# A change to a kernel

A Trainium2 kernel in raw Bass. Each change is traced through the code before it is run; then its result is given, and at the end why.

## The inputs

From the reference program:

~~~python
D_MODEL = 1024
BATCH = 1
SEQ = 1024
DEPTH = 1
CHUNK = 64
HEAD_DIM = 64
A_Q_HEADS = 8
A_KV_HEADS = 2
A_GROUP = A_Q_HEADS // A_KV_HEADS
WINDOW = 128
WIN_CHUNKS = WINDOW // CHUNK
KEY_SPAN = WIN_CHUNKS * CHUNK
B_HEADS = 4
B_V_DIM = 2 * HEAD_DIM
Q_BLOCK = 128
D_FF = 4 * D_MODEL
PLE_DIM = 256
NUM_BUCKETS = 32
MAX_DISTANCE = 128
N_BIAS_HEADS = A_Q_HEADS + B_HEADS
A_Q_W = A_Q_HEADS * HEAD_DIM
A_KV_W = A_KV_HEADS * HEAD_DIM
B_QK_W = B_HEADS * 2 * HEAD_DIM
B_V_W = B_HEADS * B_V_DIM
IN_W = A_Q_W + 2 * A_KV_W + 2 * B_QK_W + B_V_W
MIX_W = A_Q_W + B_V_W
EPS = 1e-6
kernel_name = "hybrid_swa_sink_diffattn_block"
_drawn_inputs = setup_inputs
def setup_inputs(seed: int = 0) -> dict:
    key = jax.random.key(seed)
    ks = jax.random.split(key, 20)
    f32 = jnp.float32
    nrm = lambda k, shape, s: jax.random.normal(k, shape, f32) * s
    gain = lambda k, shape: 1.0 + 0.05 * jax.random.normal(k, shape, f32)
    return {
        "x": nrm(ks[0], (BATCH, SEQ, D_MODEL), 1.0),
        "p": nrm(ks[1], (DEPTH, BATCH, SEQ, PLE_DIM), 1.0),
        "attn_norm_g": gain(ks[2], (DEPTH, D_MODEL)),
        "w_in": nrm(ks[3], (DEPTH, D_MODEL, IN_W), D_MODEL ** -0.5),
        "rel_bias": nrm(ks[4], (NUM_BUCKETS, N_BIAS_HEADS), 0.5),
        "sinks": nrm(ks[5], (DEPTH, A_Q_HEADS), 1.0),
        "lam_q1": nrm(ks[6], (DEPTH, HEAD_DIM), 0.1),
        "lam_k1": nrm(ks[7], (DEPTH, HEAD_DIM), 0.1),
        "lam_q2": nrm(ks[8], (DEPTH, HEAD_DIM), 0.1),
        "lam_k2": nrm(ks[9], (DEPTH, HEAD_DIM), 0.1),
        "subln_g": gain(ks[10], (DEPTH, B_V_DIM)),
        "w_out": nrm(ks[11], (DEPTH, MIX_W, D_MODEL), MIX_W ** -0.5),
        "mlp_norm_g": gain(ks[12], (DEPTH, D_MODEL)),
        "w_up": nrm(ks[13], (DEPTH, D_MODEL, D_FF), D_MODEL ** -0.5),
        "w_down": nrm(ks[14], (DEPTH, D_FF, D_MODEL), D_FF ** -0.5),
        "ple_norm_g": gain(ks[15], (DEPTH, D_MODEL)),
        "w_ple_gate": nrm(ks[16], (DEPTH, D_MODEL, D_MODEL), D_MODEL ** -0.5),
        "w_ple_proj": nrm(ks[17], (DEPTH, PLE_DIM, D_MODEL), PLE_DIM ** -0.5),
        "final_norm_g": gain(ks[18], (D_MODEL,)),
    }
def setup_inputs(seed=0):
    import zlib
    import numpy as np
    out = dict(_drawn_inputs(seed))
    spreads = {}
    factors = {'sinks': 8.0, 'lam_q1': 104.816, 'lam_k2': 101.248, 'ple_norm_g': 23.09, 'lam_k1': 2.943}
    for name, (base, spread) in spreads.items():
        noise = np.random.default_rng([zlib.crc32(name.encode()), seed]).standard_normal(out[name].shape)
        drawn = base * np.exp(spread * noise) if base else spread * noise
        out[name] = __import__('jax').numpy.asarray(drawn.astype(out[name].dtype))
    for name, factor in factors.items():
        out[name] = (out[name] * factor).astype(out[name].dtype)
    return out
~~~

## The kernel

This version passes the check below. Parts that the changes do not touch are left out, as marked.

~~~python
from contextlib import ExitStack
import numpy as np
import concourse.bass as bass
from concourse import mybir
ALU = mybir.AluOpType
ACT = mybir.ActivationFunctionType
F32 = mybir.dt.float32
F32R = mybir.dt.float32r
AX_X = mybir.AxisListType.X
P = 128
T = 1024
D = 1024
DT = D // P
TT = T // P
HALF = T // 2
HD = 64
A_HEADS, B_HEADS = 8, 4
CHUNKS = 8
# ... lines 19 to 25 left out
N_SLOT = 2 * TT
# ... lines 27 to 34 left out
DONE0 = MLP0 - 2
ORDER = (0, 7, 1, 6, 2, 5, 3, 4)
B11, T1, T2, B22, T3, T4, B21 = range(7)
UP = (B11, T1, T2, B21, T3, B22, T4)
STREAMED = (B11, T1, B21, B22, T4)
# ... lines 40 to 75 left out
def pairs_of(c):
    y, x = (1, 0), (3, 2)
    for n in range(c + 1):
        a, third, b, d = (3, 0, 1, 2) if n == 0 else (y[0], y[1], x[0], x[1])
        x, y = (a, d), (third, b)
    return a, b, third, d
# ... lines 82 to 95 left out
def build(nc, x, p, attn_norm_g, w_in, rel_bias, sinks, lam_q1, lam_k1, lam_q2, lam_k2, subln_g, w_out,
          mlp_norm_g, w_up, w_down, ple_norm_g, w_gate, w_ple, final_norm_g, onehot, out):
    ctx = ExitStack()
    with ctx:
# ... lines 100 to 104 left out
        def at(name, shape, dtype, offset):
            return nc.alloc_sbuf_tensor_at(name, shape, dtype, offset=offset)
        def sem(name):
            return ctx.enter_context(nc.semaphore(name))
        KB_ = 1024
        a_u = area(64 * KB_)
        a_h = area(36 * KB_)
        a_z = area(68 * KB_)
        a_ring = area(24 * KB_)
        a_rstd = area(4 * KB_)
        a_acc = area(4 * KB_)
        a_sq = area(4 * KB_)
# ... lines 117 to 123 stand in the diff
        h = at("h", [P, DT * T], F32, a_h)
        k_b = [at(f"k_b{s}", [P, T], F32, a_h + 8 * s * KB_) for s in range(2)]
# ... lines 126 to 142 left out
        at_a = [at("at_a0", [P, T], F32, a_z + 52 * KB_), at("at_a1", [P, T], F32, a_z + 40 * KB_)]
        bias_a = at("bias_a", [P, A_HEADS * 256], F32, a_z + 60 * KB_)
        z_hi = at("z_hi", [P, DT * T], F32R, a_z)
# ... lines 146 to 153 stand in the diff
        p_raw = at("p_raw", [P, TT * PLE], F32, a_z + 52 * KB_)
        pw_raw = at("pw_raw", [P, 4 * P], F32, a_z + 60 * KB_)
        temp = [at("temp0", [P, T], F32, a_z + 64 * KB_), at("temp1", [P, T], F32, a_h + 32 * KB_)]
        y_out = at("y_out", [P, TT * D], F32, a_z)
        w_raw = at("w_raw", [P, 2 * D], F32, a_ring)
        raw_x = [at("raw_x0", [P, D], F32, a_acc), at("raw_x1", [P, D], F32, a_sq)]
# ... lines 160 to 170 left out
        def small(name, n, parts=P):
            return at(name, [parts, n], F32, area((4 * n + 31) // 32 * 32))
# ... lines 173 to 183 left out
        ssq, mean = small("ssq", 8), small("mean", 8)
        ssq_b = small("ssq_b", 16)
        rs8 = small("rs8", 8)
# ... lines 187 to 197 stand in the diff
            return bank((4, 6, 0, 2, 4, 6, 4, 6)[t], 2)
        def keys_b(k):
# ... lines 200 to 218 left out
        blk_done = sem("blk_done")
# ... lines 220 to 235 left out
        mean_ok, pow_ok = sem("mean_ok"), sem("pow_ok")
# ... lines 237 to 250 left out
        a_s, a_r, a_k, a_n, a_m = sem("a_s"), sem("a_r"), sem("a_k"), sem("a_n"), sem("a_m")
        a_e, a_d, a_rd, a_nr = sem("a_e"), sem("a_d"), sem("a_rd"), sem("a_nr")
        a_t, a_at, a_o = sem("a_t"), sem("a_at"), sem("a_o")
        a_hi, a_lo = sem("a_hi"), sem("a_lo")
        h_back, h_back2 = sem("h_back"), sem("h_back2")
# ... lines 256 to 262 stand in the diff
        raw_x_full = [sem("raw_x_full0"), sem("raw_x_full1")]
        up_copied, up_third, up_sum = sem("up_copied"), sem("up_third"), sem("up_sum")
        b11_hi, b21_hi, b12_ok, b22_hi = sem("b11_hi"), sem("b21_hi"), sem("b12_ok"), sem("b22_hi")
        sums_raw, sums_hi, sums_ready = sem("sums_raw"), sem("sums_hi"), sem("sums_ready")
        b11_lo, t_lo, b21_lo, b22_lo = sem("b11_lo"), sem("t_lo"), sem("b21_lo"), sem("b22_lo")
        lo_saved = [sem(f"lo_saved{n}") for n in range(len(STREAMED))]
# ... lines 269 to 286 left out
        def wait_taken(engine, name, half):
            engine.wait_ge(job_free[JOB_BANK[name, half]], JOB_TURN[name, half] + 1)
# ... lines 289 to 305 left out
        def up_product(c, n):
            return stage_block(2 * c, n)
# ... lines 308 to 311 left out
        def a22_slot(g):
            return (g // 2 + g) % 2
# ... lines 314 to 317 left out
        def up_hi_at(x):
            return (B11, B21, B22, T4, T1, T2, T3).index(x) * 2 * T
        def up_lo_at(c, x):
            if x in STREAMED:
                return stream(c, STREAMED.index(x)) % 2 * 2 * T
            return {T2: 2, T3: 3}[x] * 2 * T
        def down_bank(c, n, i):
            a, b, third, d = pairs_of(c)
            pair = ((a, d), (third, b))[n % 2][i // 2]
# ... lines 327 to 332 stand in the diff
        win_v, wout_v, wgate_v = kview(w_in), kview(w_out), kview(w_gate)
        wup_v, wdown_v, wple_v = kview(w_up), kview(w_down), kview(w_ple)
        wout_a = w_out.rearrange("(k p) n -> p k n", p=HD)
        @block.sync
        def _(sp):
            def raw(s):
# ... lines 339 to 377 left out
            for c in range(4):
                h0 = 4 * (c % 2) + 2 * (c // 2)
# ... lines 380 to 422 left out
            def load_part(dst, full, g, kk, cols):
                c = g // 2
                if g % 2 == 0:
                    src = wup_v[:, 4 * kk:4 * kk + 4, c * HALF + cols * 256:c * HALF + (cols + 1) * 256]
                    sp.dma_start(dst.rearrange("p (k m) -> p k m", m=256), src).then_inc(full, 32)
                else:
                    src = wdown_v[:, 4 * c + 2 * kk:4 * c + 2 * kk + 2, cols * HALF:(cols + 1) * HALF]
                    sp.dma_start(dst.rearrange("p (k m) -> p k m", m=HALF), src).then_inc(full, 32)
            def load_a11(g):
                load_part(w_raw[:, 0:D], raw_full[0], g, 0, 0)
            def load_a21(g):
                load_part(w_raw[:, D:2 * D], raw_full[1], g, 0, 1)
# ... lines 435 to 441 stand in the diff
                m = stream(c, i)
                sp.dma_start(up_lo[:, m % 2 * 2 * T:(m % 2 + 1) * 2 * T].bitcast(F32), lo_save[i]).then_inc(lo_in[m % 2], 16)
            for j in range(DT):
# ... lines 445 to 450 stand in the diff
                    sp.wait_ge(b11_lo, 4)
                    save_lo(0, up_lo[:, 0:2 * T])
            sp.wait_ge(lo_done, OUT1 + 7)
# ... lines 454 to 464 stand in the diff
                g = 2 * c
                if c:
                    sp.wait_ge(blk_done, up_product(c, 0) + 1 - DONE0)
                    load_lo(c, 2)
                sp.wait_ge(s_pool, 2 * g + 2)
                sp.wait_ge(s_dve, 2 * g + 2)
# ... lines 471 to 473 left out
                if c:
                    sp.wait_ge(blk_done, up_product(c, 1) + 1 - DONE0)
                    load_lo(c, 3)
                else:
# ... lines 478 to 483 stand in the diff
                sp.wait_ge(blk_done, up_product(c, 3) + 1 - DONE0)
                if c == 0:
                    sp.wait_ge(lo_saved[2], 16)
                    sp.wait_ge(lo_saved[4], 16)
                load_lo(c, 4)
                sp.wait_ge(lo_done, up_product(c, 6) + 1)
                load_a12(g + 1)
                sp.wait_ge(blk_done, up_product(c, 5) + 1 - DONE0)
                if c == 0:
                    for n in (0, 1, 3):
                        sp.wait_ge(lo_saved[n], 16)
# ... lines 495 to 535 left out
            for t in range(TT - 1):
# ... lines 537 to 540 left out
                sp.dma_start(out[0, t * P:(t + 1) * P, :], y_out[:, t * D:(t + 1) * D]).then_inc(y_out_sp, 16)
            sp.wait_ge(y_out_sp, 16 * (TT - 1))
        @block.gpsimd
        def _(pool):
            def split_lo(b, s):
                pool.wait_ge(hi_done, b + 1)
                nc.gpsimd.tensor_tensor(w_lo[:, s * D:(s + 1) * D], w_raw[:, s * D:(s + 1) * D],
                                        w_hi[:, s * D:(s + 1) * D].bitcast(F32), ALU.subtract).then_inc(lo_done, 1)
            nc.gpsimd.memset(ident[:, :], 0.0).then_inc(gpool, 1)
            pool.wait_ge(gpool, 1)
            nc.gpsimd.affine_select(out=ident[:, :], in_=ident[:, :], compare_op=ALU.not_equal, fill=1.0, base=0,
# ... lines 552 to 558 stand in the diff
                                        u_tokens(u_hi, t).bitcast(F32), ALU.subtract).then_inc(x_lo, 1)
            def root(n):
                pool.wait_ge(mean_ok, n)
                nc.gpsimd.tensor_tensor(rs8[:, :], mean[:, :], mhalf[:, :], ALU.pow).then_inc(pow_ok, 1)
# ... lines 563 to 620 left out
            slot = [w_raw[:, 0:D], w_raw[:, D:2 * D]]
            def raw_lo(b, raw):
                s = b % 2
                pool.wait_ge(hi_done, b + 1)
                nc.gpsimd.tensor_tensor(w_lo[:, s * D:(s + 1) * D], raw, w_hi[:, s * D:(s + 1) * D].bitcast(F32),
                                        ALU.subtract).then_inc(lo_done, 1)
            def sum_s2(g):
                pool.wait_ge(s_dve, 2 * g + 1)
                pool.wait_ge(lo_done, stage_block(g, 0) + 1)
                nc.gpsimd.tensor_tensor(slot[0], s_sum[:, :], slot[0], ALU.subtract).then_inc(s_pool, 1)
            def sum_s4(g):
# ... lines 632 to 638 stand in the diff
                    split_lo(OUT1 + j + 2, j % 2)
                elif j == DT - 2:
                    raw_lo(MLP0, slot[0])
# ... lines 642 to 645 left out
            def square(b, j, n, clears):
                pool.wait_ge(ps_free, DT + j + 1)
                pool.wait_ge(sq_ok, DT + n + clears)
                hj = h[:, bass.ds(j * T, T)]
                nc.gpsimd.tensor_tensor(sqt[:, :], hj, hj, ALU.mult).then_inc(sq_t, 1)
                pool.wait_ge(sq_t, DT + n + 1)
                nc.gpsimd.tensor_tensor(acc[:, :], acc[:, :], sqt[:, :], ALU.add).then_inc(sq_ok, 1)
# ... lines 653 to 662 stand in the diff
                    raw_lo(up_product(c, 1), s_sum[:, :])
                raw_lo(up_product(c, 2), slot[0])
                if c:
                    sum_s4(g)
                    raw_lo(up_product(c, 3), a12[:, :])
# ... lines 668 to 674 stand in the diff
                raw_lo(up_product(c, 6), a22[:, :])
                if c == CHUNKS - 1:
                    break
                g += 1
                a22, a12 = raw_x[a22_slot(g)], raw_x[1 - a22_slot(g)]
# ... lines 680 to 722 left out
        def _(act):
# ... lines 724 to 727 left out
            slot = [w_raw[:, 0:D], w_raw[:, D:2 * D]]
# ... lines 729 to 878 left out
            for v in range(N_SLOT):
                step_a(v)
            def gained_piece(x, i, j, half):
# ... lines 882 to 895 stand in the diff
            def first_hi(b, raw):
                s = b % 2
                act.wait_ge(job_done, block_end(b - 2))
                nc.scalar.copy(w_hi[:, s * D:(s + 1) * D], raw).then_inc(hi_done, 1)
            square_half(DT - 1)
            act.wait_ge(a_o, N_SLOT)
            act.wait_ge(sp_lo, 2 * B_HEADS)
            for i in range(4):
                gained_piece(B11, i, i, 0).then_inc(b11_hi, 1)
            early_hi(OUT1 + 2)
            for i in range(4):
                gained_piece(B21, i, i + 4, 0).then_inc(b21_hi, 1)
            for n, j in enumerate(OUT_ORDER):
                if n and n < DT - 2:
                    early_hi(OUT1 + n + 2)
                elif n == DT - 2:
                    act.wait_ge(raw_full[0], raw_count(0))
                    first_hi(MLP0, slot[0])
# ... lines 914 to 940 stand in the diff
                if c:
                    act.wait_ge(dn_free, 32 * (c - 1) + 30)
                    nc.scalar.copy(bank(2 * b, 2), bank(2 * a, 2)).then_inc(up_copied, 1)
                else:
                    nc.scalar.copy(bank(2 * a, 2), bank(2 * b, 2)).then_inc(up_copied, 1)
            def copy_third(c):
                _, _, third, _ = pairs_of(c)
                act.wait_ge(blk_done, up_product(c, 1) + 1 - DONE0)
                nc.scalar.copy(block_raw[RAW[T4]][:, :], bank(2 * third, 2)).then_inc(up_third, 1)
            for c in range(CHUNKS):
                g = 2 * c
                a22, a12 = a22_slot(g), 1 - a22_slot(g)
                last = c == CHUNKS - 1
                if c:
# ... lines 955 to 991 stand in the diff
                                     scale=g_col[:, 16 + e:17 + e]).then_inc(act_hi, 1)
            def square_tile(e):
                act.wait_ge(sq_ok, 2 * DT + 2 + e)
                nc.scalar.activation(sqt[:, :], h[:, e * T:(e + 1) * T], ACT.Square).then_inc(sq_t, 1)
# ... lines 996 to 1054 left out
        def _(pe):
# ... lines 1056 to 1325 left out
            def sums(n, bank_, squares, missing=0):
                pe.wait_ge(sq_ok, (DT + 1) * n + DT - missing)
# ... lines 1328 to 1332 left out
            def step(o, w0, s, xh, xl, first, last, onto=False):
                wh, wl = w_hi[:, s * D + w0:s * D + w0 + P], w_lo[:, s * D + w0:s * D + w0 + P]
                for m, (w, xx) in enumerate(((wh, xh), (wh, xl), (wl, xh))):
                    mm = nc.tensor.matmul(o, w, xx, start=(first and m == 0), stop=(last and m == 2),
                                          skip_group_check=onto)
# ... lines 1338 to 1343 stand in the diff
                    return
                i = STREAMED.index(x)
                m = stream(c, i)
# ... lines 1347 to 1353 stand in the diff
                o = (b if c == 0 else a, third, b, a, b, d, b)[n]
                s = up_product(c, n) % 2
                pe.wait_ge(lo_done, up_product(c, n) + 1)
# ... lines 1357 to 1370 left out
                if 1 in tiles:
                    mm.then_inc(blk_done, 1)
            def products(c, n):
                b = product(c, n)
                x = (B11, T1, T2, B22, T3, T4, B21)[n]
                xh, xl = block_hi[n % 3], block_lo[RAW[x] if n else B11_LO]
                pe.wait_ge(lo_done, b + 1)
# ... lines 1378 to 1384 stand in the diff
                        pe.wait_ge(dn_free, 32 * c + 16 + 2 * i + 2)
                    for kk in range(2):
                        mm = step(down_bank(c, n, i), kk * HALF + i * P, b % 2, xh[:, half_of(kk)], xl[:, half_of(kk)],
                                  n in (0, 1, 5, 6) and kk == 0, kk == 1, n in (2, 3, 4))
                    mm.then_inc(p_done if i < 3 else blk_done, 1)
            def last_tile(e, row, halves, kks=range(2)):
                b = product(CHUNKS - 1, e // 2)
                hi = ((block_hi[0], block_hi[2]), (block_lo[RAW[T1]], block_hi[1]))[row]
                lo = ((block_lo[B11_LO], block_lo[B12_RAW]), (block_lo[RAW[B21]], block_lo[RAW[B22]]))[row]
                for half in halves:
                    for kk in kks:
                        k = 2 * row + kk
                        mm = step(bank(2 * (e % 4) + half), k * 2 * P + e % 2 * P, b % 2, hi[half][:, half_of(kk)],
                                  lo[half][:, half_of(kk)], k == 0, k == 3)
                return mm
# ... lines 1400 to 1405 stand in the diff
                        spread(2, 4)
                        up_products(c, n, range(1, 2))
                    else:
                        up_products(c, n)
                if c < CHUNKS - 1:
                    for n in range(7):
                        products(c, n)
# ... lines 1413 to 1419 stand in the diff
            for e in range(2):
                last_tile(e, 1, range(1)).then_inc(blk_done if e else p_done, 1)
            for e in range(2, DT):
# ... lines 1423 to 1429 stand in the diff
                last_tile(e, 1, range(2)).then_inc(blk_done if e % 2 else p_done, 1)
# ... lines 1431 to 1501 left out
        def _(dve):
# ... lines 1503 to 1623 left out
            def lo_a(v):
                j0 = 2 * (v % 2)
                hi, lo = u_tokens(u_hi, v // 2, j0, j0 + 2), u_tokens(u_lo, v // 2, j0, j0 + 2)
# ... lines 1627 to 1741 left out
            def gained_lo(j, g0, n):
                dve.wait_ge(act_hi, n + 1)
                nc.vector.scalar_tensor_tensor(out=z_lo[:, bass.ds(j * T, T)], in0=h[:, bass.ds(j * T, T)],
                                               scalar=g_col[:, bass.ds(g0 + j, 1)],
                                               in1=z_hi[:, bass.ds(j * T, T)].bitcast(F32), op0=ALU.mult,
                                               op1=ALU.subtract).then_inc(act_ok, 1)
# ... lines 1748 to 1752 left out
            def gained_rest(x, i, j, half, out_at, hi_ok, n, out_ok):
                o = up_hi_at(x) + i * HALF
                dve.wait_ge(hi_ok, n)
                nc.vector.scalar_tensor_tensor(out=up_lo[:, out_at:out_at + HALF],
# ... lines 1757 to 1789 stand in the diff
                dve.wait_ge(raw_full[1], raw_count(g))
                dve.wait_ge(raw_x_full[x], 32 * (g + 1))
                if g:
                    dve.wait_ge(lo_done, stage_block(g - 1, 5 if g % 2 else 3) + 1)
                nc.vector.tensor_tensor(s_sum[:, :], w_raw[:, D:2 * D], raw_x[x][:, :], ALU.add).then_inc(s_dve, 1)
            def sum_s3(g):
                dve.wait_ge(s_pool, 2 * g + 1)
                dve.wait_ge(s_dve, 2 * g + 1)
                nc.vector.tensor_tensor(w_raw[:, D:2 * D], raw_x[a22_slot(g)][:, :], w_raw[:, 0:D],
                                        ALU.subtract).then_inc(s_dve, 1)
            take_out(DT - 1, 0)
            for i in range(4):
# ... lines 1802 to 1814 stand in the diff
                                               scalar=g_col[:, bass.ds(g0 + j, 1)],
                                               in1=z_hi[:, bass.ds(j * T, T)].bitcast(F32), op0=ALU.mult,
                                               op1=ALU.subtract).then_inc(act_ok, 1)
            def first_blocks():
                dve.wait_ge(blk_done, up_product(0, 0) + 1 - DONE0)
                dve.wait_ge(lo_saved[0], 16)
                for i in range(4):
                    gained_rest(B21, i, i + 4, 0, i * HALF, b21_hi, i + 1, b21_lo)
                dve.wait_ge(blk_done, up_product(0, 1) + 1 - DONE0)
                dve.wait_ge(lo_saved[1], 16)
                for i in range(4):
                    gained_rest(B22, i, i + 4, 1, 2 * T + i * HALF, b22_hi, i + 1, b22_lo)
            def plus_third(c, to, n):
                a, b, third, d = pairs_of(c)
                dve.wait_ge(blk_done, up_product(c, n) + 1 - DONE0)
                dve.wait_ge(up_third, c + 1)
                if c:
                    dve.wait_ge(dn_free, 32 * c)
# ... lines 1833 to 1857 stand in the diff
                    if i < 3:
                        dve.wait_ge(p_done, 21 * c + 3 * n + i + 1)
                    else:
                        dve.wait_ge(blk_done, product(c, n) + 1 - DONE0)
# ... lines 1862 to 1866 left out
                    low, high = h[:, i * T:(i + 1) * T], h[:, (i + 4) * T:(i + 5) * T]
                    if n in (0, 6):
                        to = [low[:, half_of(0)]]
                    elif n in (2, 3):
                        to = [low[:, half_of(1)]]
                    elif n == 1:
                        to = [high[:, half_of(1)]]
                    elif n == 5:
                        to = [high[:, half_of(0)]]
                    else:
# ... lines 1877 to 1883 stand in the diff
                last = c == CHUNKS - 1
# ... lines 1885 to 1889 left out
                dve.wait_ge(blk_done, up_product(c, 3) + 1 - DONE0)
# ... lines 1891 to 1895 left out
                plus_third(c, third, 4)
                dve.wait_ge(up_sum, 2 * c + 2)
# ... lines 1898 to 1932 stand in the diff
                gather(c, 4)
                sum_s1(g + 2)
# ... lines 1935 to 2017 left out
~~~

## The check

Each version is built for the chip and then run in the instruction-level simulator with its race detector on. The run must end, and the outputs must be finite and agree with the reference within bounds. A version can fail by a data race, a semaphore race, a deadlock, NaN or inf, wrong values, a read of memory that it has not written, or a refusal by the build. The simulator fills memory that was never written with NaN and refuses most reads of bytes that still belong to an earlier tile.

## Change 1, to the kernel above

~~~diff
--- before.py
+++ after.py
@@ -117,7 +117,6 @@
         u_hi = [at(f"u_hi{r}", [P, DT * HALF], F32R, a_u + 32 * r * KB_) for r in range(2)]
         u_lo = [at(f"u_lo{r}", [P, DT * HALF], F32R, a_u + (32 * r + 16) * KB_) for r in range(2)]
         up_lo = at("up_lo", [P, 4 * 2 * T], F32R, a_u)
-        t_raw = [[at(f"t_raw{x}_{i}", [P, HALF], F32, a_u + (8 * x + 2 * i) * KB_) for i in range(4)] for x in (1, 2, 3)]
         z_lo = at("z_lo", [P, DT * T], F32R, a_u)
         block_lo = [at(f"block_lo{n}", [P, T], F32R, a_u + (32 + 4 * n) * KB_) for n in range(8)]
         block_raw = [at(f"block_raw{n}", [P, T], F32, a_u + (32 + 4 * n) * KB_) for n in range(8)]
@@ -146,8 +145,7 @@
         up_hi = at("up_hi", [P, 7 * 2 * T], F32R, a_z)
         block_hi = [at(f"block_hi{n}", [P, T], F32R, a_z + (56 + 4 * n) * KB_) for n in range(3)]
         t4_lo = at("t4_lo", [P, 2 * T], F32R, a_z + 56 * KB_)
-        t4_raw = [at(f"t4_raw{i}", [P, HALF], F32, a_z + (56 + 2 * i) * KB_) for i in range(4)]
-        b12_raw = [at(f"b12_raw{n}", [P, HALF], F32, a_z + (64 + 2 * n) * KB_) for n in range(2)]
+        first_a12 = at("first_a12", [P, D], F32, a_z + 64 * KB_)
         s_sum = at("s_sum", [P, D], F32, a_h + 32 * KB_)
         ple_hi = at("ple_hi", [P, 2 * T + 4 * P], F32R, a_z + 32 * KB_)
         ple_lo = at("ple_lo", [P, 2 * T + 4 * P], F32R, a_z + 42 * KB_)
@@ -187,11 +185,12 @@
         mean_b = small("mean_b", 8)
         rs_b = small("rs_b", 8)
         mhalf, gb = small("mhalf", 8), small("gb", 1)
-        mone = small("mone", 8)
         assert base[0] <= nc.sbuf_usable_end, base[0] - nc.sbuf_usable_end
         ps = ctx.enter_context(nc.psum_tensor("ps", [P, 8 * 512], F32))
         def bank(b, n=1):
             return ps[:, 512 * b:512 * (b + n)]
+        def b12_bank(i):
+            return bank((2, 3, 2, 5)[i])
         def y_banks(t):
             return bank((0, 4, 2)[t % 3], 2)
         def x_banks(t):
@@ -256,7 +255,6 @@
         act_hi, act_ok = sem("act_hi"), sem("act_ok")
         sq_t, sq_ok = sem("sq_t"), sem("sq_ok")
         z_pos, z_sq = sem("z_pos"), sem("z_sq")
-        mone_ok = sem("mone_ok")
         t_ok, s_dve, s_pool = sem("t_ok"), sem("s_dve"), sem("s_pool")
         op_hi, op_lo = sem("op_hi"), sem("op_lo")
         p_done, dn_free = sem("p_done"), sem("dn_free")
@@ -327,6 +325,9 @@
             return bank(2 * pair + i % 2)
         RAW = {B11: 0, T3: 1, B22: 2, B21: 3, T1: 4, T2: 5, T4: 6}
         B12_RAW, B11_LO = 1, 7
+        T_BANK = {T1: 0, T2: 1, T3: 4, T4: 5}
+        T_ORDER = (T1, T3, T2, T4)
+        r11, r12, r22, r21 = (block_raw[n] for n in (RAW[B11], B12_RAW, RAW[B22], RAW[B21]))
         LAST = 7 * (CHUNKS - 1)
         def kview(w):
             return w.rearrange("(k p) n -> p k n", p=P)
@@ -435,7 +436,8 @@
             def load_a22(g):
                 load_part(raw_x[a22_slot(g)][:, :], raw_x_full[a22_slot(g)], g, 1, 1)
             def load_a12(g):
-                load_part(raw_x[1 - a22_slot(g)][:, :], raw_x_full[1 - a22_slot(g)], g, 1, 0)
+                to = raw_x[1 - a22_slot(g)] if g else first_a12
+                load_part(to[:, :], raw_x_full[1 - a22_slot(g)], g, 1, 0)
             def save_lo(i, src):
                 sp.dma_start(lo_save[i], src.bitcast(F32)).then_inc(lo_saved[i], 16)
             def load_lo(c, i):
@@ -445,6 +447,8 @@
                 load_out(j, 0)
             sp.wait_ge(b_m, 2 * N_UNIT)
             load_a22(0)
+            sp.wait_ge(a_m, N_SLOT)
+            load_a12(0)
             for i, j in enumerate(OUT_ORDER):
                 load_out(j, 1, OUT1 + i)
                 if i == 4:
@@ -454,11 +458,10 @@
             load_a11(0)
             sp.wait_ge(lo_done, OUT1 + 8)
             load_a21(0)
+            sp.wait_ge(t_lo, 13)
+            save_lo(1, up_lo[:, 2 * T:4 * T])
             sp.wait_ge(t_lo, 16)
-            save_lo(1, up_lo[:, 2 * T:4 * T])
             save_lo(4, t4_lo[:, :])
-            sp.wait_ge(sq_ok, 2 * DT + 1)
-            load_a12(0)
             sp.wait_ge(b21_lo, 4)
             save_lo(2, up_lo[:, 0:2 * T])
             for c in range(CHUNKS):
@@ -478,6 +481,8 @@
                     sp.wait_ge(b22_lo, 4)
                     save_lo(3, up_lo[:, 2 * T:4 * T])
                 sp.wait_ge(lo_done, up_product(c, 3) + 1)
+                if c == 0:
+                    sp.wait_ge(sq_ok, 2 * DT + 1)
                 load_a22(g + 1)
                 sp.wait_ge(lo_done, up_product(c, 4) + 1)
                 load_a21(g + 1)
@@ -552,7 +557,6 @@
                                     pattern=[[-1, P]], channel_multiplier=1).then_inc(const_ok, 1)
             nc.gpsimd.memset(ones[:, :], 1.0).then_inc(const_ok, 1)
             nc.gpsimd.memset(mhalf[:, :], -0.5).then_inc(const_ok, 1)
-            nc.gpsimd.memset(mone[:, :], -1.0).then_inc(mone_ok, 1)
             for t in range(0, TT, 2):
                 pool.wait_ge(x_hi, t + 1)
                 nc.gpsimd.tensor_tensor(u_tokens(u_lo, t), temp[0][:, :].rearrange("p (j t) -> p j t", t=P),
@@ -632,7 +636,8 @@
                 x = 1 - a22_slot(g)
                 pool.wait_ge(raw_x_full[x], 32 * (g + 1))
                 pool.wait_ge(lo_done, stage_block(g, 2) + 1)
-                nc.gpsimd.tensor_tensor(s_sum[:, :], raw_x[x][:, :], slot[0], ALU.subtract).then_inc(s_pool, 1)
+                a12 = raw_x[x] if g else first_a12
+                nc.gpsimd.tensor_tensor(s_sum[:, :], a12[:, :], slot[0], ALU.subtract).then_inc(s_pool, 1)
             add_square(DT - 1)
             for j in range(DT):
                 if j < DT - 2:
@@ -653,10 +658,9 @@
             def clear_acc(stats):
                 pool.wait_ge(stat, stats)
                 nc.gpsimd.memset(acc[:, :], 0.0).then_inc(sq_ok, 1)
-            pool.wait_ge(mone_ok, 1)
             for c in range(CHUNKS):
                 g = 2 * c
-                a22, a12 = raw_x[a22_slot(g)], raw_x[1 - a22_slot(g)]
+                a22, a12 = raw_x[a22_slot(g)], raw_x[1 - a22_slot(g)] if c else first_a12
                 if c:
                     raw_lo(up_product(c, 0), slot[0])
                     sum_s2(g)
@@ -668,7 +672,7 @@
                 else:
                     raw_lo(up_product(c, 3), a12[:, :])
                     pool.wait_ge(mean_ok, 2)
-                    nc.gpsimd.tensor_tensor(rs8[:, :], mean[:, :], mone[:, :], ALU.pow).then_inc(pow_ok, 1)
+                    nc.gpsimd.tensor_tensor(rs8[:, :], mean[:, :], mhalf[:, :], ALU.pow).then_inc(pow_ok, 1)
                     sum_s4(g)
                 raw_lo(up_product(c, 4), slot[1])
                 raw_lo(up_product(c, 5), s_sum[:, :])
@@ -882,14 +886,11 @@
                 o = up_hi_at(x) + i * HALF
                 return nc.scalar.activation(up_hi[:, o:o + HALF], h[:, j * T + half * HALF:j * T + (half + 1) * HALF],
                                             ACT.Copy, scale=g_col[:, 8 + j:9 + j])
-            def t_pieces(i):
-                act.wait_ge(sums_raw, 4 * i + 3)
-                for x, raw in zip((T1, T2, T3), t_raw):
-                    o = up_hi_at(x) + i * HALF
-                    nc.scalar.copy(up_hi[:, o:o + HALF], raw[i][:, :]).then_inc(sums_hi, 1)
-                o = up_hi_at(T4) + i * HALF
-                act.wait_ge(sums_raw, 4 * i + 4)
-                nc.scalar.copy(up_hi[:, o:o + HALF], t4_raw[i][:, :]).then_inc(sums_hi, 1)
+            def t_piece(i, n):
+                x = T_ORDER[n]
+                o = up_hi_at(x) + i * HALF
+                act.wait_ge(sums_raw, 4 * i + (n + 1 if x != T2 else 4))
+                nc.scalar.copy(up_hi[:, o:o + HALF], bank(T_BANK[x])).then_inc(sums_hi, 1)
             def slot_hi(b, s, n):
                 act.wait_ge(raw_full[s], raw_count(n))
                 raw_hi(b, slot[s])
@@ -914,27 +915,41 @@
                 elif n == DT - 1:
                     act.wait_ge(s_dve, 1)
                     first_hi(MLP0 + 1, s_sum[:, :])
+                if n % 2 == 0 and n:
+                    for m in range(1, 4):
+                        t_piece(n // 2 - 1, m)
                 wait_taken(act, f"O{j}", 1)
                 if n % 2 == 0:
                     if j >= 2:
-                        act.wait_ge(sums_raw, 4 * (j - 2) + 3)
-                    nc.scalar.activation(b12_raw[j % 2][:, :], h[:, j * T + HALF:(j + 1) * T], ACT.Copy,
+                        act.wait_ge(sums_raw, 4 * (j - 2) + 4)
+                        act.wait_ge(t_lo, 4 * (j - 1))
+                    nc.scalar.activation(b12_bank(j), h[:, j * T + HALF:(j + 1) * T], ACT.Copy,
                                          scale=g_col[:, 8 + j:9 + j]).then_inc(b12_ok, 1)
                 else:
                     gained_piece(B22, j - 4, j, 1).then_inc(b22_hi, 1)
                 square_half(DT + n)
-                if n % 2:
-                    t_pieces(j - 4)
+                if n % 2 == 0:
+                    t_piece(j, 0)
+            for m in range(1, 4):
+                t_piece(3, m)
             def sum_hi(b, raw, ready, n):
                 act.wait_ge(ready, n)
                 raw_hi(b, raw)
             def round_block(dst, raw, ready, n):
                 act.wait_ge(ready, n)
-                nc.scalar.copy(dst[:, :], raw[:, :]).then_inc(op_hi, 1)
+                nc.scalar.copy(dst[:, :], raw).then_inc(op_hi, 1)
+            def square_hidden(c, m, raw, to):
+                act.wait_ge(z_pos, 4 * c + m + 1)
+                nc.scalar.activation(to, raw[:, :], ACT.Square).then_inc(z_sq, 1)
             def round_down(c, n, ready, count):
                 if n >= 3:
                     act.wait_ge(blk_done, product(c, n - 3) + 1 - DONE0)
-                round_block(block_hi[n % 3], block_raw[RAW[(B11, T1, T2, B22, T3, T4, B21)[n]]], ready, count)
+                _, _, third, d = pairs_of(c)
+                if n in (1, 2):
+                    raw = bank(2 * (d if n == 1 else third), 2)
+                else:
+                    raw = block_raw[RAW[(B11, T1, T2, B22, T3, T4, B21)[n]]][:, :]
+                round_block(block_hi[n % 3], raw, ready, count)
             def copy_first(c):
                 a, b, _, _ = pairs_of(c)
                 act.wait_ge(blk_done, up_product(c, 0) + 1 - DONE0)
@@ -955,37 +970,46 @@
                     sum_hi(up_product(c, 1), s_sum[:, :], s_dve, 2 * g + 1)
                 copy_first(c)
                 sum_hi(up_product(c, 2), slot[0], s_pool, 2 * g + 1)
-                sum_hi(up_product(c, 3), raw_x[a12][:, :], raw_x_full[a12], 32 * (g + 1))
+                sum_hi(up_product(c, 3), (raw_x[a12] if c else first_a12)[:, :], raw_x_full[a12], 32 * (g + 1))
                 copy_third(c)
+                sum_hi(up_product(c, 4), slot[1], s_dve, 2 * g + 2)
                 if c == 0:
                     take_rstd(2, 4)
-                sum_hi(up_product(c, 4), slot[1], s_dve, 2 * g + 2)
                 sum_hi(up_product(c, 5), s_sum[:, :], s_pool, 2 * g + 2)
+                square_hidden(c, 0, r11, r11[:, :])
+                if c == 0:
+                    act.wait_ge(lo_saved[4], 16)
                 round_down(c, 0, z_sq, 4 * c + 1)
                 sum_hi(up_product(c, 6), raw_x[a22][:, :], raw_x_full[a22], 32 * (g + 1))
+                square_hidden(c, 1, r22, r22[:, :])
                 if last:
                     break
                 g += 1
                 a22, a12 = a22_slot(g), 1 - a22_slot(g)
                 slot_hi(product(c, 0), 0, g)
-                round_down(c, 1, t_ok, 4 * c + 1)
+                _, _, _, d = pairs_of(c)
+                square_hidden(c, 2, r12, bank(2 * d, 2))
+                round_down(c, 1, t_ok, 4 * c + 3)
                 sum_hi(product(c, 1), s_sum[:, :], s_dve, 2 * g + 1)
-                round_down(c, 2, t_ok, 4 * c + 2)
+                round_down(c, 2, t_ok, 4 * c + 3)
+                square_hidden(c, 3, r21, r21[:, :])
                 sum_hi(product(c, 2), slot[0], s_pool, 2 * g + 1)
                 round_down(c, 3, z_sq, 4 * c + 2)
                 sum_hi(product(c, 3), s_sum[:, :], s_pool, 2 * g + 2)
-                round_down(c, 4, t_ok, 4 * c + 4)
+                round_down(c, 4, t_ok, 4 * c + 1)
                 sum_hi(product(c, 4), slot[1], s_dve, 2 * g + 2)
-                round_down(c, 5, t_ok, 4 * c + 3)
+                round_down(c, 5, t_ok, 4 * c + 4)
                 sum_hi(product(c, 5), raw_x[a22][:, :], raw_x_full[a22], 32 * (g + 1))
                 round_down(c, 6, z_sq, 4 * c + 4)
                 sum_hi(product(c, 6), raw_x[a12][:, :], raw_x_full[a12], 32 * (g + 1))
                 slot_hi(up_product(c + 1, 0), 0, g + 1)
-            round_block(block_hi[1], block_raw[RAW[B22]], z_sq, 4 * CHUNKS - 2)
+            round_block(block_hi[1], r22[:, :], z_sq, 4 * CHUNKS - 2)
             slot_hi(product(CHUNKS - 1, 0), 0, LAST_STAGE)
-            round_block(block_hi[2], block_raw[B12_RAW], z_sq, 4 * CHUNKS - 1)
+            square_hidden(CHUNKS - 1, 2, r12, r12[:, :])
+            round_block(block_hi[2], r12[:, :], z_sq, 4 * CHUNKS - 1)
             slot_hi(product(CHUNKS - 1, 1), 1, LAST_STAGE)
-            round_block(block_lo[RAW[T1]], block_raw[RAW[B21]], z_sq, 4 * CHUNKS)
+            square_hidden(CHUNKS - 1, 3, r21, r21[:, :])
+            round_block(block_lo[RAW[T1]], r21[:, :], z_sq, 4 * CHUNKS)
             def gained_hi(e):
                 act.wait_ge(ps_free, e + 1)
                 nc.scalar.activation(z_hi[:, e * T:(e + 1) * T], h[:, e * T:(e + 1) * T], ACT.Copy,
@@ -1338,6 +1362,8 @@
                 return mm
             def lo_ready(c, n):
                 x = UP[n]
+                if c == 0 and n == 0:
+                    pe.wait_ge(sums_raw, 10)
                 if x not in STREAMED:
                     if c == 0:
                         pe.wait_ge(t_lo, 16)
@@ -1347,7 +1373,7 @@
                 if m >= 4:
                     pe.wait_ge(lo_in[m % 2], stream_count(m))
                 else:
-                    pe.wait_ge((b11_lo, t_lo, b21_lo, b22_lo)[i], (4, 16, 4, 4)[i])
+                    pe.wait_ge((b11_lo, t_lo, b21_lo, b22_lo)[i], (4, 15, 4, 4)[i])
             def up_products(c, n, tiles=range(2)):
                 a, b, third, d = pairs_of(c)
                 x = UP[n]
@@ -1378,7 +1404,12 @@
                 pe.wait_ge(op_lo, 7 * c + n + 1)
                 for i in range(4):
                     if n < 2 and i in (0, 2):
-                        pe.wait_ge(z_sq, 4 * c + (1, 3, 2, 4)[2 * n + i // 2])
+                        if (n, i) == (0, 2):
+                            pe.wait_ge(op_lo, 7 * c + 2)
+                        elif (n, i) == (1, 0):
+                            pe.wait_ge(t_ok, 4 * c + 4)
+                        else:
+                            pe.wait_ge(z_pos, 4 * c + (1, 4)[n])
                     elif n in (2, 3, 4, 5):
                         pe.wait_ge(dn_free, 32 * c + 4 * (n - 2) + i + 1)
                     elif n == 6:
@@ -1400,6 +1431,7 @@
             for c in range(CHUNKS):
                 for n in range(7):
                     if (c, n) == (0, 2):
+                        pe.wait_ge(t_lo, 16)
                         sums(1, 5, acc_mlp)
                     if (c, n) == (0, 3):
                         up_products(c, n, range(1))
@@ -1413,7 +1445,7 @@
             pe.wait_ge(lo_done, product(CHUNKS - 1, 0) + 1)
             pe.wait_ge(op_lo, LAST + 3)
             for e in range(2):
-                pe.wait_ge(z_sq, 4 * (CHUNKS - 1) + 1 + e)
+                pe.wait_ge(z_pos, 4 * (CHUNKS - 1) + 1 + e)
                 last_tile(e, 0, range(2))
                 last_tile(e, 1, range(1, 2))
             pe.wait_ge(op_lo, LAST + 4)
@@ -1423,7 +1455,7 @@
                 if e % 2 == 0:
                     pe.wait_ge(lo_done, product(CHUNKS - 1, e // 2) + 1)
                 if e < 4:
-                    pe.wait_ge(z_sq, 4 * (CHUNKS - 1) + 1 + e)
+                    pe.wait_ge(z_pos, 4 * (CHUNKS - 1) + 1 + e)
                 else:
                     pe.wait_ge(ps_free, e - 3)
                 last_tile(e, 0, range(2))
@@ -1757,33 +1789,34 @@
                                                in0=h[:, j * T + half * HALF:j * T + (half + 1) * HALF],
                                                scalar=g_col[:, 8 + j:9 + j], in1=up_hi[:, o:o + HALF].bitcast(F32),
                                                op0=ALU.mult, op1=ALU.subtract).then_inc(out_ok, 1)
-            def token_sums(i):
-                t1, t2, t3 = (raw[i][:, :] for raw in t_raw)
+            def token_sum(i, n):
+                x = T_ORDER[n]
+                out = bank(T_BANK[x])
                 g0, g4 = g_col[:, 8 + i:9 + i], g_col[:, 12 + i:13 + i]
                 h0 = h[:, i * T:i * T + HALF]
                 h40, h41 = h[:, (i + 4) * T:(i + 4) * T + HALF], h[:, (i + 4) * T + HALF:(i + 5) * T]
-                dve.wait_ge(b12_ok, i + 1)
-                b12 = b12_raw[i % 2][:, :]
-                nc.vector.scalar_tensor_tensor(out=t1, in0=h0, scalar=g0, in1=b12, op0=ALU.mult,
-                                               op1=ALU.subtract).then_inc(sums_raw, 1)
-                nc.vector.scalar_tensor_tensor(out=t3, in0=h41, scalar=g4, in1=b12, op0=ALU.mult,
-                                               op1=ALU.subtract).then_inc(sums_raw, 1)
-                dve.wait_ge(sums_raw, 4 * i + 1)
-                nc.vector.scalar_tensor_tensor(out=t2, in0=h41, scalar=g4, in1=t1, op0=ALU.mult,
-                                               op1=ALU.add).then_inc(sums_raw, 1)
-                dve.wait_ge(sums_raw, 4 * i + 3)
-                nc.vector.scalar_tensor_tensor(out=t4_raw[i][:, :], in0=h40, scalar=g4, in1=t2,
-                                               op0=ALU.mult, op1=ALU.subtract).then_inc(sums_raw, 1)
-            def sums_rest(i):
-                dve.wait_ge(sums_raw, 4 * i + 4)
-                for n, (x, raw) in enumerate(zip((T1, T2, T3), t_raw)):
-                    o, to = up_hi_at(x) + i * HALF, (n + 1) * 2 * T + i * HALF
-                    dve.wait_ge(sums_hi, 4 * i + n + 1)
-                    nc.vector.tensor_tensor(up_lo[:, to:to + HALF], raw[i][:, :], up_hi[:, o:o + HALF].bitcast(F32),
-                                            ALU.subtract).then_inc(t_lo, 1)
-                o = up_hi_at(T4) + i * HALF
-                dve.wait_ge(sums_hi, 4 * i + 4)
-                nc.vector.tensor_tensor(t4_lo[:, i * HALF:(i + 1) * HALF], t4_raw[i][:, :],
+                if x == T1:
+                    in0, g, in1, op = h0, g0, b12_bank(i), ALU.subtract
+                    dve.wait_ge(b12_ok, i + 1)
+                    if i:
+                        dve.wait_ge(sums_raw, 4 * i)
+                        dve.wait_ge(t_lo, 4 * i)
+                elif x == T3:
+                    in0, g, in1, op = h41, g4, b12_bank(i), ALU.subtract
+                elif x == T2:
+                    in0, g, in1, op = h41, g4, bank(T_BANK[T1]), ALU.add
+                else:
+                    in0, g, in1, op = h40, g4, bank(T_BANK[T2]), ALU.subtract
+                    dve.wait_ge(sums_raw, 4 * i + 3)
+                nc.vector.scalar_tensor_tensor(out=out, in0=in0, scalar=g, in1=in1, op0=ALU.mult,
+                                               op1=op).then_inc(sums_raw, 1)
+            def sum_rest(i, n):
+                x = T_ORDER[n]
+                o = up_hi_at(x) + i * HALF
+                to = (up_lo_at(0, x) if x != T4 else 0) + i * HALF
+                dve.wait_ge(sums_raw, 4 * i + n + 1)
+                dve.wait_ge(sums_hi, 4 * i + n + 1)
+                nc.vector.tensor_tensor((t4_lo if x == T4 else up_lo)[:, to:to + HALF], bank(T_BANK[x]),
                                         up_hi[:, o:o + HALF].bitcast(F32), ALU.subtract).then_inc(t_lo, 1)
             def sum_s1(g):
                 x = a22_slot(g)
@@ -1802,13 +1835,18 @@
                 gained_rest(B11, i, i, 0, i * HALF, b11_hi, i + 1, b11_lo)
             dve.wait_ge(h_back2, 32)
             for n, j in enumerate(OUT_ORDER):
-                if n == DT - 1:
-                    sum_s1(0)
                 take_out(j, 1)
-                if n % 2:
-                    wait_taken(dve, f"O{j}", 1)
-                    token_sums(j - 4)
-                    sums_rest(j - 4)
+                wait_taken(dve, f"O{j}", 1)
+                if n % 2 == 0:
+                    token_sum(j, 0)
+                    sum_rest(j, 0)
+                    if n == DT - 2:
+                        sum_s1(0)
+                else:
+                    for m in range(1, 4):
+                        token_sum(j - 4, m)
+                    for m in range(1, 4):
+                        sum_rest(j - 4, m)
             def gained_lo(j, g0, n):
                 dve.wait_ge(act_hi, n + 1)
                 nc.vector.scalar_tensor_tensor(out=z_lo[:, bass.ds(j * T, T)], in0=h[:, bass.ds(j * T, T)],
@@ -1833,25 +1871,21 @@
                 nc.vector.tensor_tensor(bank(2 * to, 2), bank(2 * b, 2), block_raw[RAW[T4]][:, :], ALU.subtract
                                         ).then_inc(up_sum, 1)
             def hidden(c, m, pair, half, raw):
-                n = 4 * c + m
                 z = bank(2 * pair, 2).rearrange("p (i t) -> p i t", t=HALF)
                 to = raw[:, :].rearrange("p (i t) -> p i t", t=HALF)
                 r = rstd[:, half_of(half)].unsqueeze(1).to_broadcast([P, 2, HALF])
                 nc.vector.scalar_tensor_tensor(out=to, in0=z, scalar=0.0, in1=r, op0=ALU.max,
                                                op1=ALU.mult).then_inc(z_pos, 1)
-                dve.wait_ge(z_pos, n + 1)
-                nc.vector.scalar_tensor_tensor(out=to, in0=z, scalar=0.0, in1=to, op0=ALU.max,
-                                               op1=ALU.mult).then_inc(z_sq, 1)
             def rest(count, lo, raw, hi):
                 dve.wait_ge(op_hi, count)
-                nc.vector.tensor_tensor(block_lo[lo][:, :], block_raw[raw][:, :], hi[:, :].bitcast(F32),
-                                        ALU.subtract).then_inc(op_lo, 1)
+                nc.vector.tensor_tensor(block_lo[lo][:, :], raw, hi[:, :].bitcast(F32), ALU.subtract).then_inc(op_lo, 1)
             def rest_of(c, n):
+                _, _, third, d = pairs_of(c)
                 x = RAW[(B11, T1, T2, B22, T3, T4, B21)[n]]
-                rest(7 * c + n + 1, B11_LO if n == 0 else x, x, block_hi[n % 3])
-            def block_sum(to, low, high, op=ALU.subtract):
-                nc.vector.tensor_tensor(block_raw[to][:, :], block_raw[low][:, :], block_raw[high][:, :],
-                                        op).then_inc(t_ok, 1)
+                raw = bank(2 * (d if n == 1 else third), 2) if n in (1, 2) else block_raw[x][:, :]
+                rest(7 * c + n + 1, B11_LO if n == 0 else x, raw, block_hi[n % 3])
+            def block_sum(to, low, high):
+                nc.vector.tensor_tensor(to, low, high, ALU.subtract).then_inc(t_ok, 1)
             def gather(c, n):
                 d0 = 32 * c + 4 * n if n < 5 else 32 * c + 4 * n + 4
                 for i in range(4):
@@ -1877,7 +1911,6 @@
                         to = [high[:, half_of(0)], high[:, half_of(1)]]
                     for hq in to:
                         nc.vector.tensor_tensor(hq, o, hq, ALU.add).then_inc(dn_free, 1)
-            r11, r12, r22, r21 = (block_raw[n] for n in (RAW[B11], B12_RAW, RAW[B22], RAW[B21]))
             for c in range(CHUNKS):
                 a, b, third, d = pairs_of(c)
                 g = 2 * c
@@ -1898,35 +1931,37 @@
                 hidden(c, 1, third, 1, r22)
                 if last:
                     dve.wait_ge(z_sq, 4 * c + 2)
-                    rest(LAST + 2, RAW[B22], RAW[B22], block_hi[1])
+                    rest(LAST + 2, RAW[B22], r22[:, :], block_hi[1])
                 dve.wait_ge(blk_done, up_product(c, 5) + 1 - DONE0)
                 hidden(c, 2, d, 1, r12)
                 dve.wait_ge(z_sq, 4 * c + 3)
                 if last:
-                    rest(LAST + 3, B12_RAW, B12_RAW, block_hi[2])
-                else:
-                    block_sum(RAW[T1], B12_RAW, RAW[B11])
-                    dve.wait_ge(t_ok, 4 * c + 1)
-                    block_sum(RAW[T2], RAW[B22], RAW[T1])
+                    rest(LAST + 3, B12_RAW, r12[:, :], block_hi[2])
+                    dve.wait_ge(blk_done, up_product(c, 6) + 1 - DONE0)
+                    hidden(c, 3, b, 0, r21)
+                    dve.wait_ge(z_sq, 4 * c + 4)
+                    rest(LAST + 4, RAW[B21], r21[:, :], block_lo[RAW[T1]])
+                    break
+                d2, third2 = bank(2 * d, 2), bank(2 * third, 2)
+                block_sum(block_raw[RAW[T3]][:, :], r22[:, :], d2)
+                dve.wait_ge(t_ok, 4 * c + 1)
+                block_sum(d2, d2, r11[:, :])
+                dve.wait_ge(t_ok, 4 * c + 2)
+                block_sum(third2, r22[:, :], d2)
                 dve.wait_ge(blk_done, up_product(c, 6) + 1 - DONE0)
                 hidden(c, 3, b, 0, r21)
-                dve.wait_ge(z_sq, 4 * c + 4)
-                if last:
-                    rest(LAST + 4, RAW[B21], RAW[B21], block_lo[RAW[T1]])
-                    break
-                dve.wait_ge(t_ok, 4 * c + 2)
                 rest_of(c, 1)
-                block_sum(RAW[T4], RAW[B21], RAW[T2])
                 dve.wait_ge(t_ok, 4 * c + 3)
                 rest_of(c, 2)
+                dve.wait_ge(z_sq, 4 * c + 4)
+                block_sum(block_raw[RAW[T4]][:, :], r21[:, :], third2)
                 gather(c, 0)
-                block_sum(RAW[T3], RAW[B22], B12_RAW)
-                dve.wait_ge(t_ok, 4 * c + 4)
                 rest_of(c, 3)
                 sum_s3(g + 1)
                 gather(c, 1)
                 rest_of(c, 4)
                 gather(c, 2)
+                dve.wait_ge(t_ok, 4 * c + 4)
                 rest_of(c, 5)
                 gather(c, 3)
                 rest_of(c, 6)
~~~

### Trace

1. Hunks in order.
   - `t_raw`, `t4_raw`, `b12_raw`, `mone` and `mone_ok` go. `first_a12` arrives at a_z+64..68 KiB, along with `b12_bank` (banks 2,3,2,5).
   - `T_BANK` puts T1,T2,T3,T4 in banks 0,1,4,5, with `T_ORDER` T1,T3,T2,T4.
   - SP: `load_a12(0)` follows `a_m`, T1 is saved at `t_lo` 13, and `load_a22(1)` waits `sq_ok` 17.
   - Pool: `rs8` uses power -0.5.
   - ACT: `t_piece`, b12 into PSUM, `square_hidden`, new counts, and `take_rstd` one place later.
   - PE: new waits on `sums_raw`, `t_lo`, `z_pos`, `op_lo` and `t_ok`.
   - DVE: token sums in PSUM, one-pass `hidden`, and T1/T2 blocks held in pairs d and third.

2. Arithmetic. Before, relu(z)·(relu(z)·r) with r = mean^-1. Now ACT squares relu(z)·r with r = mean^-0.5, so the value is equal. The block sums are T3=r22-d2, T1=d2-r11, T2=r22-T1 and T4=r21-T2, the same formulas as before. `r12` and `block_raw[RAW[T3]]` are both block 1. T3 overwrites r12 only after `dve.wait_ge(z_sq, 4 * c + 3)`, when ACT has read it.

3. Token sums, i=0. T1 waits `b12_ok` 1, reads bank 2 and writes bank 0 (`sums_raw` 1). `sum_rest(0,0)` waits `sums_raw` 1 and `sums_hi` 1, giving `t_lo` 1. Next come T3 into bank 4 (2), T2 from bank 0 into bank 1 (3), and T4 after `sums_raw` 3 into bank 5 (4). T2 has no wait of its own on T1; the earlier `dve.wait_ge(sums_raw, 4 * i + n + 1)` with n=0 supplies it. Each instruction has one PSUM tensor input and fp32 output, which is legal.

4. Could ACT and DVE collide in a bank? ACT reads T3 (bank 4) from `sums_raw` 4i+2 on, while DVE touches banks 0, 1 and 5. ACT reads T2 (bank 1) only at 4i+4, after T4 has read it. T1's second reader starts after `sums_hi` 4i+1. For i=1..3, T1 waits `sums_raw` 4i and `t_lo` 4i, so no T bank is rewritten before both consumers finish. No collision within the group.

5. b12 banks. j=2 reuses bank 2 behind `sums_raw` 4 and `t_lo` 4. j=3 writes bank 5, which held T4 of i=2, whose last reader is `sum_rest(2,3)`, `t_lo` 12. The explicit waits give only `sums_raw` 8 and `t_lo` 8. Is that a race? `t_piece(2,3)` precedes it on ACT with `sums_raw` 12. The DVE read is covered only by `wait_taken(act, "O3", 1)`. DVE waits the same count after `take_out(j, 1)`, and `take_out(3, 1)` is issued after `sum_rest(2,3)`. The Trainium skill's VectorE page calls the queue strict FIFO, a following op starting only once the pipe is empty, so its completion follows that read. The body of `take_out` is left out, so that it supplies this increment is inferred. T4(3) then overwrites b12(3) after `sums_raw` 15, past T3's read at 14.

6. Does PE enter these banks in time? Pairs for c=0: a=3, third=0, b=1, d=2.
   - Up product 0 writes banks 2,3 after `sums_raw` 10: T1(2)=9 and T3(2)=10 are the last b12 reads there.
   - Up product 1 writes banks 0,1 after `t_lo` 15 (13 T1, 14 T3, 15 T2).
   - `sums(1, 5, acc_mlp)` uses bank 5 after the added `t_lo` 16.
   - All close. The banks of the O jobs are left out, so their distance from 0..5 cannot be decided.

7. Saves. `up_lo[2T:4T]` holds T1; its last piece is `t_lo` 13, so the early save is complete data. T4 is saved at 16. `t4_lo` (56..64) overlaps `block_hi[0]` and `block_hi[1]`; ACT waits `lo_saved[4]` 16 before the first round, with the second behind it in the queue. Up product 6 reads the reloaded copy.

8. `first_a12`. It overlaps `bias_a`, `temp[0]` and `block_hi[2]`. The load waits `a_m` 16; whether that is the last bias read sits in left-out lines. `block_hi[2]` is first written by `round_down(0,2)`, behind ACT's `sum_hi(up_product(c, 5))` on `s_pool` 2, which `sum_s4(0)` raises after pool's `raw_lo` of the same buffer. Readers (ACT, `raw_lo`, `sum_s4`) all use the new name for g=0. `raw_x[1]`, on the bytes of `sqt`, is now first loaded by `load_a22(1)` behind `sq_ok` 17. Its semaphore has counted 32 by then and reaches 64, matching 32*(g+1).

9. Could the new SP wait deadlock? It blocks `load_out(j,1)` until the final `a_m`. Printed `early_hi` calls start at OUT1+2 after the slot loop; those for OUT1 and OUT1+1 are left out, so only a placement inside `step_a` before the last `a_m` would hang. Nothing printed shows one.

10. ACT/DVE cycle at the end of the out loop. DVE at n=5 waits `sums_hi` 12 from ACT n=6, after `first_hi(MLP0)`, which waits PE block OUT1+6 and load a11. Those need takes already made through n=5 and `lo_done` OUT1+7 from pool j=4. DVE at n=6 waits `sums_hi` 13, issued by ACT before its `s_dve` 1 wait at n=7. `sum_s1(0)` needs `lo_done` OUT1+8, pool j=5. No printed cycle.

11. Chunk loop, c=0. ACT: square 0 (`z_pos` 1), round 0, square 1, square 2 into pair d after `z_pos` 3. DVE then makes `t_ok` 1,2,3, with self-waits at 1 and 2 before the dependent sums. ACT rounds T1 and T2 at 3, then squares r21 at `z_pos` 4. DVE `rest_of(1)`, `rest_of(2)`, `z_sq` 4, T4 gives `t_ok` 4. ACT's round 4 needs `t_ok` 1 and round 5 needs 4. A middle chunk, c=3, has the same steps at 12+k. Every value is reachable, because hidden 3 waits only for up product 6.

12. PE down products. n=0, i=0 in a waits `z_pos` 4c+1. n=0, i=2 in d waits `op_lo` 7c+2, after T1's last read. n=1, i=0 in third waits `t_ok` 4c+4, after T2's last read. n=1, i=2 in b waits `z_pos` 4c+4. The `op_lo` 7c+2 producer needs no down product, since `round_down` waits on products only for n>=3.

13. Last chunk, c=7. Squares 2 and 3 are in SBUF in place, with `z_sq` 31 and 32, and the rounds wait 30, 31, 32. DVE rests follow through `op_hi`. `last_tile` waits `z_pos` 29..32, by which the z banks have been read.

14. `take_rstd(2, 4)` moved past up-4's hi. Up 5's hi still follows it on ACT, so PE cannot overwrite pair d first. Pair b is live from up products 0 and 2, third from 1 and a from `copy_first`, leaving only d for `spread`. DVE's `sum_s3(0)` placement is left out.

15. Weighing: no fault follows from printed lines. The riskiest access is ACT's b12(3) write into bank 5 over T4(2), closed by `wait_taken(act, f"O{j}", 1)` together with DVE order. Residual risks are the unseen O-job banks, `a_m` as guard of 64..68 KiB, and early OUT1 rounding. A pass is forecast.

Verdict before the run: it passes the check (chance of passing: 75 in 100).

### Result

The version passed the check. It also gave the right result on a Trainium2 chip.

## Why change 1 passed

A near version failed with a data race:

~~~text
RaceCondition: Single-core race (core 0)
WRITE(block_hi0_108) without proper synchronization with prior op READ(t4_lo_111) that updates lo_saved4 to 16, but this WRITE only waited on lo_saved4 >= 0. The prior op is SDMA packets on HWDGE queue of SP (qSPDynamicHW) engines 0,1,2,3,4,5,6,7,8,9,10,11,12,13,14,15 (#143 on engine 0).
Prior Instruction I-360 :  SP DMACopy wait:S[t_lo]>=16 out=[dt.float32@lo_save4_set:[[2048, 128], [1, 2048]]] in=[dt.float32@t4_lo_111_set:[[2048, 128], [1, 2048]]] queue=qSPDynamicHW mode=Copy oob_is_err=True cce_op=AluOpType.bypass single_packet=False ant_dge_precooked=True  update:S[lo_saved4]+=16
[cut]
~~~

From that version to this one:

~~~diff
--- before.py
+++ after.py
@@ -978,4 +978,6 @@
                 sum_hi(up_product(c, 5), s_sum[:, :], s_pool, 2 * g + 2)
                 square_hidden(c, 0, r11, r11[:, :])
+                if c == 0:
+                    act.wait_ge(lo_saved[4], 16)
                 round_down(c, 0, z_sq, 4 * c + 1)
                 sum_hi(up_product(c, 6), raw_x[a22][:, :], raw_x_full[a22], 32 * (g + 1))
~~~

`t4_lo` is `[P, 2 * T]` `F32R` at `a_z + 56 * KB_`, so it fills 56 to 64 KiB of `a_z`. `block_hi[0]` and `block_hi[1]` are 4 KiB each at 56 and 60 KiB, the same bytes. SP copies `t4_lo` to DRAM with `save_lo(4, t4_lo[:, :])`, while ACT's `round_down(c, 0, z_sq, 4 * c + 1)` writes `block_hi[0]` at c=0.

The near version differs only by `act.wait_ge(lo_saved[4], 16)`. Its message names this pair: WRITE(block_hi0_108) against READ(t4_lo_111), with ACT having waited only for `lo_saved4 >= 0`. With the wait, all 16 increments have arrived before the first rounding. The second rounding, into `block_hi[1]`, is a later ACT instruction behind the same wait. By the skill's DMA page, only the full 16 shows that the transfer has finished on every engine.

The earlier kernel has no such wait printed on ACT. Its likely protection was queue order: `load_a12(0)` was issued after `save_lo(4, ...)` on the SP queue, and ACT waited for that load's full count before up product 3. The DMA page says that when a later descriptor of one queue and engine completes, an earlier one has finished reading. Change 1 issues `load_a12(0)` long before the save, so that cover is gone and the direct wait is needed.

The trace in hindsight. The forecast was right. Step 7 decided it: it names the overlap at 56 to 64 KiB and the line that closes it. It does not say why the wait became necessary, and step 15 ranks bank 5 as the riskiest access instead.

Step 5 is false in "The Trainium skill's VectorE page calls the queue strict FIFO, a following op starting only once the pipe is empty": strict FIFO stands on the PSUM and TensorE pages, and the VectorE page says a next op that is not held starts earlier. Step 11 is false in "hidden 3 waits only for up product 6": `z_sq` 4c+3, `t_ok` 4c+1 and `t_ok` 4c+2 stand before it on DVE. Its conclusion survives.

Steps 5, 6, 8, 9 and 14 leaned on left-out lines. The pass settles those doubts for the simulator; the separate chip run gave right values.

To carry over. When a change issues a DMA load earlier than a DMA save on the same queue, check whether a wait on that load was also what ordered the save's read before a later overwrite, and whether the overwriting engine now waits for the save's full count.
